# A change to a kernel

A Trainium2 kernel in raw Bass. Each change is traced through the code before it is run; then its result is given, and at the end why.

## The inputs

From the reference program:

~~~python
D_MODEL = 2048
BATCH = 1
SEQ = 512
DEPTH = 2
N_EVEN = (DEPTH + 1) // 2
N_ODD = DEPTH // 2
RWKV_WIDTH = D_MODEL // 2
RWKV_HEAD = 64
RWKV_HEADS = RWKV_WIDTH // RWKV_HEAD
RWKV_LORA = 64
S5_WIDTH = D_MODEL // 2
S5_GROUP = 16
S5_GROUPS = S5_WIDTH // S5_GROUP
S5_STATE = 64
A_IN = 4 * RWKV_WIDTH + 2 * RWKV_LORA
B_IN = 2 * S5_WIDTH
EVEN_IN = A_IN + B_IN
EVEN_MIX = RWKV_WIDTH + S5_WIDTH
MLA_HEADS = 16
QK_NOPE = 128
QK_ROPE = 64
V_HEAD = 128
Q_LORA = 512
KV_LORA = 512
MLA_WIDTH = MLA_HEADS * V_HEAD
ODD_IN = Q_LORA + KV_LORA + QK_ROPE + MLA_WIDTH
ROPE_BASE = 10000.0
Q_BLOCK = 128
NORM_EPS = 1e-6
LNX_EPS = 64e-5
kernel_name = 'hybrid_rwkv7_s5_mla_trunk'
~~~

The reference program's inputs, by name, type and shape:

~~~text
x: float32 [1, 512, 2048]
c: float32 [1, 2048]
positions: int32 [1, 512]
ev_ada_w: float32 [1, 2048, 6144]
ev_ada_b: float32 [1, 6144]
ev_norm_pre: float32 [1, 2048]
ev_norm_post: float32 [1, 2048]
ev_w_in: float32 [1, 2048, 6272]
ev_mu: float32 [1, 4224]
ev_w0: float32 [1, 1024]
ev_w2: float32 [1, 64, 1024]
ev_a0: float32 [1, 1024]
ev_a2: float32 [1, 64, 1024]
ev_k_k: float32 [1, 1024]
ev_k_a: float32 [1, 1024]
ev_r_k: float32 [1, 1024]
ev_lnx_g: float32 [1, 1024]
ev_lnx_b: float32 [1, 1024]
ev_lam_re: float32 [1, 64, 64]
ev_lam_im: float32 [1, 64, 64]
ev_log_dt: float32 [1, 64]
ev_b_re: float32 [1, 64, 64, 16]
ev_b_im: float32 [1, 64, 64, 16]
ev_c_re: float32 [1, 64, 16, 64]
ev_c_im: float32 [1, 64, 16, 64]
ev_d: float32 [1, 1024]
ev_glu_w: float32 [1, 1024, 1024]
ev_glu_b: float32 [1, 1024]
ev_w_out: float32 [1, 2048, 2048]
od_ada_w: float32 [1, 2048, 6144]
od_ada_b: float32 [1, 6144]
od_norm_pre: float32 [1, 2048]
od_norm_post: float32 [1, 2048]
od_w_in: float32 [1, 2048, 3136]
od_q_norm: float32 [1, 512]
od_w_q_up: float32 [1, 512, 3072]
od_kv_norm: float32 [1, 512]
od_w_kv_up: float32 [1, 512, 4096]
od_w_out: float32 [1, 2048, 2048]
~~~

## The kernel

This version passes the check below. Parts that the changes do not touch are left out, as marked.

~~~python
import concourse.bass as bass
from concourse import mybir
from contextlib import ExitStack
import numpy as np
F32 = mybir.dt.float32
F32R = mybir.dt.float32r
ALU = mybir.AluOpType
ACT = mybir.ActivationFunctionType
AX = mybir.AxisListType
P = 128
D = 2048
L = 512
# ... lines 13 to 32 left out
LNX_EPS = 64e-5
# ... lines 34 to 44 left out
VECTORS = (("c", 16), ("mu", 33), ("pre0", 16), ("ab0", 32), ("w0", 8), ("a0", 8),
           ("kk", 8), ("ka", 8), ("rk", 8), ("lnxg", 8), ("lnxb", 8), ("glub", 8),
# ... lines 47 to 51 left out
class Chain:
    def __init__(self, eng, sem):
        self.eng, self.sem, self.base, self.n = eng, sem, 0, 0
# ... lines 55 to 59 left out
    def wait(self):
        self.eng.wait_ge(self.sem, self.base + self.n)
    def enter(self, i, per, first=0):
        self.saved, self.per = self.base + self.n, per
        self.base, self.n = i * per + (self.saved - first * per), 0
# ... lines 65 to 67 left out
class Banks:
# ... lines 69 to 76 left out
    def copies(self, key):
        who = self.engine(key)
        return [k for k, r in self.jobs if r == who].index(key) + 1
    def total(self, who):
        return sum(r == who for _, r in self.jobs)
# ... lines 82 to 86 left out
def rwkv_jobs():
# ... lines 88 to 93 left out
    for u in range(2):
        jobs.add(("bonus", u), "dve")
# ... lines 96 to 114 left out
    for x in ("mean", "var"):
# ... lines 116 to 154 left out
def trunk(nc, A, out):
    ctx = ExitStack()
    with ctx:
# ... lines 158 to 169 left out
        def sem(name):
            return ctx.enter_context(nc.semaphore(name))
# ... lines 172 to 224 left out
        bonus = two("bonus", [P, L])
# ... lines 226 to 231 left out
        kn, sq, root = two("kn", [P, L]), two("sq", [P, L]), two("root", [P, L])
# ... lines 233 to 237 left out
        rj = rwkv_jobs()
        y_t = [k_t[u][:, 0:4, :].rearrange("p c s -> p (c s)") for u in range(2)]
# ... lines 240 to 283 left out
        cq = sb("cq", [P, 8, L])
        ktmp = sb("ktmp", [P, L])
        pos = sb("pos", [P, L], mybir.dt.int32)
        r1, r2, rms_kv = sb("r1", [P, L]), sb("r2", [P, L]), sb("rms_kv", [P, L])
        assert top[0] <= keep + 80 * 1024
        top[0] = here
        probs = [sb(f"probs{a}", [P, TT, L]) for a in range(2)]
        qn, qp, key9 = ([sb(f"{n}{a}", [P, L]) for a in range(2)] for n in ("qn", "qp", "key"))
        v9 = sb("v9", [P, TT, 2 * P])
        assert top[0] <= keep + 80 * 1024
        top[0] = keep + 144 * 1024
        pt9 = [sb(f"pt9{n}", [P, L]) for n in range(2)]
        neg_tri = sb("neg_tri", [P, P])
        stat = sb("stat", [P, 3, 8])
        aj = attention_jobs()
        mix_tiles = y6[:, :, :].rearrange("p a (b t) -> p (a b) t", t=L)
        ps = [ctx.enter_context(nc.psum_tensor(f"ps{i}", [P, 512], F32)) for i in range(8)]
        def col(name, i, n=1):
            o = COLS[name][0]
            return cols[:, o + i:o + i + n]
        def rcol(name, i, j=0, step=1, rows=slice(0, P)):
            o, n = COLS[name]
            return cols[rows, o:o + n // step * step].rearrange("p (a b) -> p a b", b=step)[:, i, j:j + 1]
        raw_full = [sem(f"raw_full{s}") for s in range(2)]
        hi_ready, lo_ready, piece_used = sem("hi_ready"), sem("lo_ready"), sem("piece_used")
        phase_over = sem("phase_over")
        dve_chain, act_chain = sem("dve_chain"), sem("act_chain")
        cols_in, ident_in, x_in, gb_in, gp1_in = (sem(n) for n in (
            "cols_in", "ident_in", "x_in", "gb_in", "gp1_in"))
        consts_set, csilu_set = sem("consts_set"), sem("csilu_set")
        ada1_full = [sem(f"ada1_full{s}") for s in range(A_SLOTS)]
        ada2_full = [sem(f"ada2_full{s}") for s in range(2)]
        ada1_used, ada2_used = sem("ada1_used"), sem("ada2_used")
        acc_ready, mod_sums, mod_ready = sem("acc_ready"), sem("mod_sums"), sem("mod_ready")
        x_normed, x_turned, z_scaled = sem("x_normed"), sem("x_turned"), sem("z_scaled")
        z_ready, root_done = sem("z_ready"), sem("root_done")
        proj_out = sem("proj_out")
        mixed = sem("mixed")
        res_stored = [sem(f"res_stored{s}") for s in range(2)]
        u_stored = [sem(f"u_stored{s}") for s in range(2)]
        mask_in = sem("mask_in")
        pair_in, sg_in = ([sem(f"{n}{u}") for u in range(2)] for n in ("pair_in", "sg_in"))
# ... lines 326 to 337 stand in the diff
        s_job, s_act = sem("s_job"), sem("s_act")
        s5_angle, s5_sine, s5_mag = sem("s5_angle"), sem("s5_sine"), sem("s5_mag")
        w_ready, x_ready, w3_in = sem("w_ready"), sem("x_ready"), [sem(f"w3_in{n}") for n in range(2)]
        gy_stored, gy_in, sgt_in = sem("gy_stored"), sem("gy_in"), [sem(f"sgt_in{s}") for s in range(2)]
        gy_split, glu_out, glu_mixed = sem("gy_split"), sem("glu_out"), sem("glu_mixed")
        mix_in, mix_split, out_read, h_in = (sem(n) for n in ("mix_in", "mix_split", "out_read", "h_in"))
        h_ready, h_stored = sem("h_ready"), sem("h_stored")
        rope_in, angle, rope_sine = sem("rope_in"), sem("angle"), sem("rope_sine")
        in1_read, key_rotated, key_folded = (sem(n) for n in (
            "in1_read", "key_rotated", "key_folded"))
        c_squared, c_summed, c_root, c_split = (sem(n) for n in (
            "c_squared", "c_summed", "c_root", "c_split"))
        a_job, a_act, a_dve = sem("a_job"), sem("a_act"), sem("a_dve")
        max_ready, probs_ready, o_ready, o_read = (sem(n) for n in (
            "max_ready", "probs_ready", "o_ready", "o_read"))
        block = ctx.enter_context(nc.Block())
        def load_piece(sp, k, n):
            s = n % 2
            if isinstance(k, int) and k == 0 and n < 2:
                pass
            else:
                sp.wait_ge(hi_ready, k * 2 + (n - 1))
                sp.wait_ge(lo_ready, k * 2 + (n - 1))
            sp.dma_start(raw[s][:, :], A["ws"][k + n // 2, s]).then_inc(raw_full[s], 16)
        def split_hi(act, k, n):
            s = n % 2
            act.wait_ge(raw_full[s], k * 16 + (n // 2 + 1) * 16)
            if not (isinstance(k, int) and k == 0 and n < 2):
                act.wait_ge(piece_used, k * 2 + (n - 1))
            act.activation(whi[s][:, :], raw[s][:, :], ACT.Copy).then_inc(hi_ready, 1)
        def split_lo(pool, k, n):
            s = n % 2
            pool.wait_ge(hi_ready, k * 2 + (n + 1))
            pool.tensor_tensor(wlo[s][:, :], raw[s][:, :], whi[s][:, :].bitcast(F32),
                               ALU.subtract).then_inc(lo_ready, 1)
        def piece_ready(pe, k, n):
            pe.wait_ge(hi_ready, k * 2 + (n + 1))
            pe.wait_ge(lo_ready, k * 2 + (n + 1))
        def over(eng, n):
            eng.drain().then_inc(phase_over, 1)
            eng.wait_ge(phase_over, 3 * n)
        def ada1_piece(k, n):
# ... lines 380 to 387 left out
        def _(sp):
# ... lines 389 to 437 left out
            def store_pair(k):
                for u in range(2):
                    sp.wait_ge(y_ready, k * 2 + (u + 3))
# ... lines 441 to 447 left out
            with sp.Fori(0, FT // 2 - 1) as k:
                sp.wait_ge(r_job, k * len(rj.jobs) + rj.number(("rate", 1)))
                for u in range(2):
                    load_lora(k + 1, u)
                sp.wait_ge(v_blocks, k * 4 + 4)
                sp.wait_ge(r_dve, k * rj.total("dve") + (1 + rj.copies(("bonus", 1))))
# ... lines 454 to 490 left out
            load_piece(sp, 0, P_GLU + 2)
            load_piece(sp, 0, P_GLU + 3)
            for n in range(2, 4):
                load_piece(sp, 0, P_GLU + 2 + n)
                sp.wait_ge(glu_mixed, n - 1)
                sp.dma_start(sgt[n % 2][:, :, :], sgate_d[n].rearrange("j p t -> p j t"))\
                  .then_inc(sgt_in[n % 2], 16)
            sp.wait_ge(glu_mixed, 4)
            sp.dma_start(x6[:, :, :], A["x"].rearrange("(a p) d -> p a d", p=P)).then_inc(h_in, 16)
            with sp.Fori(0, 8) as k:
                load_piece(sp, k, P_OUT0 + 2)
                load_piece(sp, k, P_OUT0 + 3)
            sp.wait_ge(h_ready, 1)
            sp.dma_start(h1_d.rearrange("(a p) d -> p a d", p=P), x6[:, :, :]).then_inc(h_stored, 16)
            sp.wait_ge(phase_over, 3 * 6)
            sp.wait_ge(h_stored, 16)
            sp.dma_start(pos[:, :], A["pos"].partition_broadcast(P)).then_inc(rope_in, 16)
            sp.dma_start(rope_c[:, :], A["rope_c"]).then_inc(rope_in, 16)
            sp.dma_start(fold[:, :], A["fold"]).then_inc(rope_in, 16)
            sp.dma_start(neg_tri[:, :], A["neg_tri"]).then_inc(rope_in, 16)
            load_piece(sp, 0, P_IN1 + 2)
            with sp.Fori(0, 12) as k:
                load_piece(sp, k, P_IN1 + 3)
                load_piece(sp, k, P_IN1 + 4)
            with sp.Fori(0, 8) as k:
                load_piece(sp, k, P_UP + 2)
                load_piece(sp, k, P_UP + 3)
            sp.wait_ge(mix_split, 2 * KT)
            sp.dma_start(x6[:, :, :], h1_d.rearrange("(a p) d -> p a d", p=P)).then_inc(h_in, 16)
            with sp.Fori(0, 7) as k:
                load_piece(sp, k, P_OUT1 + 2)
                load_piece(sp, k, P_OUT1 + 3)
            sp.wait_ge(h_ready, 2)
            sp.dma_start(out[0].rearrange("(a p) d -> p a d", p=P), x6[:, :, :]).then_inc(h_stored, 16)
            sp.wait_ge(h_stored, 32)
        @block.gpsimd
        def _(pool):
            pool.memset(ones[:, :], 1.0).then_inc(consts_set, 1)
            with pool.Fori(0, P_GLU // 2) as k:
                split_lo(pool, k, 0)
                split_lo(pool, k, 1)
            split_lo(pool, P_GLU // 2, 0)
# ... lines 533 to 542 stand in the diff
                    pool.tensor_tensor(sg[u][:, :], y_t[u], sg[u][:, :], ALU.mult).then_inc(y_ready, 1)
            split_lo(pool, P_GLU // 2, 1)
            with pool.Fori(P_GLU // 2 + 1, N_PIECES // 2) as k:
                split_lo(pool, k, 0)
                split_lo(pool, k, 1)
        @block.scalar
        def _(act):
            ch = Chain(act, act_chain)
            act.wait_ge(cols_in, 16)
            act.activation(csilu[:, :], col("c", 0, 16), ACT.Silu).then_inc(csilu_set, 1)
            def norm_stage(layer, xt, ztmp, squares):
                if layer == 0:
                    act.wait_ge(x_in, 16)
                else:
                    act.wait_ge(h_ready, 1)
                for t in range(TT):
                    ch(act.activation(squares[t], xt[:, t, :], ACT.Square, accum_out=small[:, t:t + 1]))
                ch.wait()
                act.activation(small[:, 4:8], small[:, 0:4], ACT.Sqrt, bias=EPS,
                               scale=1.0 / D).then_inc(root_done, 1)
                act.wait_ge(mod_ready, 2 * layer + 1)
                for k in range(KT):
                    act.wait_ge(x_turned, KT * layer + k + 1)
                    if k >= 2:
                        act.wait_ge(z_ready, KT * layer + k - 1)
                    act.activation(ztmp[:, k % 2, :], ps[2 + k % 2][:, :], ACT.Identity,
                                   bias=modc[layer][:, k:k + 1],
                                   scale=modc[layer][:, 16 + k:17 + k]).then_inc(z_scaled, 1)
            norm_stage(0, xt, ztmp, [w[:, :] for w in (*whi, *wlo)])
            split_hi(act, 0, 0)
            over(act, 1)
            split_hi(act, 0, 1)
            act.wait_ge(piece_used, 1)
            act.activation(shift[:, 0, 1:257], ps[7][:, 0:256], ACT.Copy).then_inc(proj_out, 1)
            act.activation(shift[:, 0, 257:], ps[7][:, 256:], ACT.Copy).then_inc(proj_out, 1)
            split_hi(act, 0, 2)
            act.wait_ge(mixed, 1)
            act.activation(lo_in[0:64, :], lo_in[0:64, :], ACT.Tanh)
            def copy_group(k, u):
                split_hi(act, k * 2, 2 * u + 3)
                split_hi(act, k * 2, 2 * u + 4)
                act.wait_ge(piece_used, k * 4 + (2 * u + 3))
# ... lines 585 to 587 left out
            def store_group(k, u, silu):
                act.wait_ge(mixed, k * 2 + (u + 2))
                if silu:
                    ch(act.activation(res[u][:, :, :], res[u][:, :, :], ACT.Silu))
                    ch.wait()
                act.dma_start(mixed_d[k * 2 + u].rearrange("j p t -> p j t"),
                              res[u][:, :, :]).then_inc(res_stored[u], 16)
            with act.Fori(0, 6) as k:
                ch.enter(k, 2)
                for u in range(2):
                    copy_group(k, u)
                    store_group(k, u, False)
                ch.leave(6)
            with act.Fori(6, 8) as k:
                ch.enter(k, 4, 6)
                for u in range(2):
                    copy_group(k, u)
                    store_group(k, u, True)
                ch.leave(2)
            def u_group(k, u, first):
                split_hi(act, k * 2, 2 * u + 3)
                split_hi(act, k * 2, 2 * u + 4)
                act.wait_ge(piece_used, k * 4 + (2 * u + 3))
                if not first:
                    act.wait_ge(u_stored[u], (k - 8) * 16)
                for t in range(TT):
                    o = act.activation(ures[u][:, t, :], ps[4 - 4 * u + t][:, 0:256], ACT.Copy)
                    if t < TT - 1:
                        ch(o)
                o.then_inc(proj_out, 1)
                ch.wait()
                act.wait_ge(proj_out, k * 2 + (u + 3))
                act.dma_start(u_d.rearrange("(a p) (g w) -> g p a w", p=P, w=256)[(k - 8) * 2 + u],
                              ures[u][:, :, :]).then_inc(u_stored[u], 16)
            for k in range(8, 10):
                for u in range(2):
                    u_group(k, u, k == 8)
            for k in range(10, 12):
                for u in range(2):
                    if k * 4 + 2 * u + 4 < P_GLU:
                        split_hi(act, k * 2, 2 * u + 3)
                        split_hi(act, k * 2, 2 * u + 4)
                    act.wait_ge(piece_used, k * 4 + (2 * u + 3))
                    act.wait_ge(res_stored[u], 16 * (k - 2))
                    ch(act.activation(res[u][:, 0, :], ps[4 + 2 * u][:, :], ACT.Silu))
                    act.activation(res[u][:, 1, :], ps[5 + 2 * u][:, :], ACT.Silu).then_inc(proj_out, 1)
                    ch.wait()
                    act.wait_ge(proj_out, k * 2 + (u + 3))
                    act.dma_start(sgate_d[(k - 10) * 2 + u].rearrange("j p t -> p j t"),
                                  res[u][:, :, :]).then_inc(res_stored[u], 16)
            over(act, 2)
# ... lines 639 to 645 stand in the diff
                for u in range(2):
                    act.wait_ge(pair_in[u], k * 32 + 32)
                    act.activation(sq[u][:, :], rkv[u][:, 1, :], ACT.Square,
                                   scale=rcol("kk", k, u, 2)).then_inc(key_squared, 1)
                for u in range(2):
                    b = job(("decay", u))
                    act.activation(cum[u][:, :], b[:, :], ACT.Sigmoid,
                                   bias=rcol("w0", k, u, 2)).then_inc(r_act, 1)
                    b = job(("rate", u))
                    act.activation(rate[u][:, :], b[:, :], ACT.Sigmoid,
                                   bias=rcol("a0", k, u, 2)).then_inc(r_act, 1)
                for u in range(2):
                    for h in range(2):
                        act.activation(
                            v_d[u][64 * h:64 * h + 64, :, 64 * h:64 * h + 64],
                            rkv[u][64 * h:64 * h + 64, 2, :].rearrange("p (c t) -> p c t", c=NC),
# ... lines 662 to 668 stand in the diff
                        "p (c t) -> p c t", c=NC), ACT.Exp, scale=-DECAY))
                    act.activation(shrink[u][:, :], cum[u][:, :], ACT.Exp, scale=DECAY)\
                       .then_inc(exp_done, 1)
                act.wait_ge(y_ready, k * 2 + 2)
                for u in range(2):
                    for x, to in (("b", b_t), ("k", k_t), ("v", v_t)):
                        for c in range(0, NC, 4):
# ... lines 676 to 681 stand in the diff
                            b = job((x, c, u))
                            act.activation(wu[u][:, n, :], b[:, 0:P], ACT.Copy).then_inc(r_act, 1)
                for u in range(2):
                    act.wait_ge(y_centred, k * 2 + (u + 1))
# ... lines 686 to 693 stand in the diff
            act.activation(e1[0][:, :], lam[:, 2, :], ACT.Exp).then_inc(s5_mag, 1)
            act.wait_ge(s5_angle, 1)
            act.activation(e1[3][:, :], e1[1][:, :], ACT.Exp).then_inc(s5_mag, 1)
            act.activation(pt1[:, :, :], pw_re[:, :, :], ACT.Exp).then_inc(s5_mag, 1)
            act.activation(mag8[:, :], mag8[:, :], ACT.Exp).then_inc(s5_mag, 1)
            act.activation(e1[4][:, :], e1[2][:, :], ACT.Sin, scale=SAFE_TURN).then_inc(s5_sine, 1)
            act.activation(e1[5][:, :], e1[2][:, :], ACT.Sin, scale=SAFE_TURN / 2).then_inc(s5_sine, 1)
            act.activation(pt2[:, :, :], pw_im[:, :, :], ACT.Sin, scale=SAFE_TURN / 2).then_inc(s5_sine, 1)
            act.wait_ge(s5_sine, 3)
            act.activation(pw_im[:, :, :], pw_im[:, :, :], ACT.Sin, scale=SAFE_TURN).then_inc(s5_sine, 1)
            def job5(turn, key):
                act.wait_ge(s_job, s5_count(turn, key))
                return ps[S5_JOBS[key]]
            def group_u(k, n):
                act.wait_ge(ucm_in, k * 32 + (16 * n + 16))
                act.activation(ugm[:, :, :].rearrange("c g (j p) -> c j g p", j=T8),
                               ucm[:, :, :].rearrange("c j (g p) -> c j g p", g=GB),
                               ACT.Copy).then_inc(u_grouped, 1)
            def sines(k, n):
                act.wait_ge(s5_angle, k * 2 + (n + 2))
                ch(act.activation(cosc[n][:, :, :], turn5[:, :, :], ACT.Sin, scale=SAFE_TURN / 2))
                act.activation(sinc[n][:, :, :], turn5[:, :, :], ACT.Sin, scale=SAFE_TURN)\
                   .then_inc(s5_sine, 1)
            def front5(turn, n):
                p = job5(turn, "uc")
                act.activation(uc[n][:, :, :].rearrange("p g c -> p (g c)"), p[:, :],
                               ACT.Copy).then_inc(s_act, 1)
                for m in range(2):
                    p = job5(turn, f"wv{m}")
                    act.activation(wv[n][:, 4 * m:4 * m + 4, :].rearrange("p g c -> p (g c)"), p[:, :],
                                   ACT.Copy).then_inc(s_act, 1)
            def turn5_act(turn, b, f, g):
                p = job5(turn, "v")
                act.activation(vin[:, :, :].rearrange("p g c -> p (g c)"), p[:, :], ACT.Copy).then_inc(s_act, 1)
                if f:
                    front5(turn, f[1])
                for m in range(2):
                    p = job5(turn, f"y{m}")
                    act.activation(
                        ycm[:, :, 64 * m:64 * m + 64].rearrange("c j (g p) -> c j g p", p=GP),
                        p[0:C8, :].rearrange("c (g j p) -> c j g p", g=4, p=GP), ACT.Copy).then_inc(s_act, 1)
                if g:
# ... lines 736 to 752 left out
            def act_turn(turn, b, f, g):
                if not isinstance(turn, int) and turn[1] == 0:
                    ch.enter(turn[0], 2, 1)
# ... lines 756 to 763 left out
            for n in range(4):
# ... lines 765 to 768 left out
                ch(act.activation(gsig[u][:, 0, :], ps[2 * u][:, :], ACT.Sigmoid, bias=col("glub", 2 * n)))
                act.activation(gsig[u][:, 1, :], ps[2 * u + 1][:, :], ACT.Sigmoid,
                               bias=col("glub", 2 * n + 1)).then_inc(glu_out, 1)
# ... lines 772 to 782 left out
            def out_stage(layer):
                act.wait_ge(mix_split, KT * (layer + 1))
                act.sem_inc(out_read, 2)
                with act.Fori(0, 3) as k:
                    ch.enter(k, 6)
# ... lines 788 to 793 left out
                ch.wait()
# ... lines 795 to 797 left out
                ch.wait()
                act.activation(small[:, 4:8], small[:, 0:4], ACT.Sqrt, bias=EPS,
                               scale=1.0 / D).then_inc(root_done, 1)
# ... lines 801 to 806 left out
            act.activation(r2[:, :], r1[:, :], ACT.Sin, scale=SAFE_TURN / 2).then_inc(rope_sine, 1)
            act.wait_ge(rope_sine, 1)
            act.activation(r1[:, :], r1[:, :], ACT.Sin, scale=SAFE_TURN).then_inc(rope_sine, 1)
            for h in range(3):
                split_hi(act, 0, P_IN1 + h)
            act.sem_inc(in1_read, 2)
# ... lines 813 to 818 left out
            with act.Fori(0, 2) as k:
                ch.enter(k, 2)
# ... lines 821 to 824 left out
            with act.Fori(0, 4) as k:
                ch.enter(k, 2)
# ... lines 827 to 836 left out
            for n, to in enumerate((ktmp, rms_kv)):
                act.activation(to[:, :], ps[6 + n][:, :], ACT.Sqrt, bias=EPS, scale=1.0 / 512)\
                   .then_inc(c_root, 1)
            act.wait_ge(c_split, 8)
            act.sem_inc(a_act, aj.total("act"))
            with act.Fori(0, H // 2) as k:
# ... lines 843 to 855 left out
                for a in range(2):
                    for b in range(TT):
# ... lines 858 to 860 left out
                        act.activation(probs[a][:, b, 0:w], p[:, 0:w], ACT.Exp, scale=SCALE,
                                       bias=stat[:, 0, i:i + 1],
# ... lines 863 to 867 left out
        def _(pe):
# ... lines 869 to 948 left out
            with pe.Fori(0, FT // 2) as k:
                def has_read(*keys):
                    for who, count in (("dve", r_dve), ("act", r_act)):
                        counts = [1 + rj.copies(x) for x in keys if rj.engine(x) == who]
                        if counts:
                            pe.wait_ge(count, k * rj.total(who) + max(counts))
                def bank(key, *needs):
                    old = rj.before(key)
                    has_read(*needs, *([] if old is None else [old]))
                    return ps[rj.bank(key)]
                def mm(out_ap, a, b, start, stop):
                    return pe.matmul(out_ap, a, b, start=start, stop=stop)
                pe.wait_ge(r_act, k * rj.total("act") + 1)
                pe.wait_ge(r_dve, k * rj.total("dve") + 1)
# ... lines 963 to 971 left out
                for u in range(2):
                    b = bank(("bonus", u))
                    pe.wait_ge(bonus_in, k * 2 + (u + 1))
                    mm(b[:, :], blk1[:, :], bonus[u][:, :], True, True).then_inc(r_job, 1)
                    for x, src in (("b", b_d), ("k", k_d)):
                        for c in range(0, NC, 2):
                            b = bank(("pairs", x, u, c))
                            pe.wait_ge(operands, k * 2 + (u + 1))
# ... lines 980 to 983 left out
                    for x, src in (("b", b_d), ("k", k_d), ("v", v_d)):
                        for c in range(0, NC, 4):
                            b = bank(("turn", x, u, c))
                            if x == "v":
                                pe.wait_ge(v_blocks, k * 4 + (2 * u + 2))
# ... lines 989 to 1016 left out
                for c in range(NC):
                    old, new = c % 2, (c + 1) % 2
                    for u in range(2):
# ... lines 1020 to 1024 left out
                        else:
                            pe.wait_ge(state_zero, k * 2 + 8)
# ... lines 1027 to 1046 left out
                for u in range(2):
                    b = bank(("mean", u))
                    pe.wait_ge(y_copied, k * 2 + (u + 1))
                    mm(b[:, :], blk1[:, :], y_t[u], True, True).then_inc(r_job, 1)
                for u in range(2):
                    b = bank(("var", u))
# ... lines 1053 to 1173 left out
            with pe.Fori(0, H // 2) as k:
                def read9(*keys):
                    for who, count in (("dve", a_dve), ("act", a_act)):
                        turn = aj.total(who)
                        counts = [turn + aj.copies(x) for x in keys if aj.engine(x) == who]
                        if counts:
                            pe.wait_ge(count, k * turn + max(counts))
                def bank9(key, *needs):
                    old, counts = aj.before(key), {"dve": [], "act": []}
                    for x in (*needs, *([old] if old else [])):
                        counts[aj.engine(x)].append(aj.total(aj.engine(x)) + aj.copies(x))
                    if old is None:
                        x = aj.jobs[aj.number(key) - 1 - len(aj.banks)][0]
                        counts[aj.engine(x)].append(aj.copies(x))
                    for who, count in (("dve", a_dve), ("act", a_act)):
                        if counts[who]:
                            pe.wait_ge(count, k * aj.total(who) + max(counts[who]))
# ... lines 1191 to 1262 left out
        def _(dve):
# ... lines 1264 to 1266 left out
            ch.wait()
# ... lines 1268 to 1293 left out
            def finish_columns(layer):
                m = modc[layer]
                ch(dve.tensor_tensor(m[:, :], ps[0][:, 0:32], col(f"ab{layer}", 0, 32), ALU.add))
                ch.wait()
                ch(dve.scalar_tensor_tensor(m[:, 16:32], m[:, 16:32], 1.0, col(f"pre{layer}", 0, 16),
                                            ALU.add, ALU.mult))
                ch.wait()
            def finish_gate(layer):
# ... lines 1302 to 1307 left out
                ch.wait()
                ch(dve.tensor_tensor(gp[layer][:, :], gp[layer][:, :], post_b[:, :], ALU.mult))
                ch.wait()
            def norm_x(layer, xt):
                dve.wait_ge(root_done, 2 * layer + 1)
                ch(dve.reciprocal(small[:, 8:12], small[:, 4:8]))
                ch.wait()
# ... lines 1315 to 1319 left out
                ch.wait()
                o.then_inc(x_normed, 1)
            def split_z(layer, ztmp):
                for k in range(KT):
                    dve.wait_ge(z_scaled, KT * layer + k + 1)
                    ch(dve.tensor_copy(zh[:, k, :], ztmp[:, k % 2, :]))
                    ch.wait()
# ... lines 1327 to 1333 left out
            dve.sem_inc(acc_ready, 1)
            dve.wait_ge(mod_sums, 1)
            finish_columns(0)
            dve.sem_inc(mod_ready, 1)
# ... lines 1338 to 1341 left out
            ch.wait()
            def mix(j, out_ap, mu, o_inc=None):
                ch(dve.tensor_tensor(out_ap, shift[:, j, 0:L], shift[:, j, 1:], ALU.subtract))
                ch.wait()
# ... lines 1346 to 1349 left out
            def mix_group(k, u, first):
# ... lines 1351 to 1353 left out
                ch(mix(0, res[u][:, 0, :], rcol("mu", k, 2 * u, 4)))
                mix(1, res[u][:, 1, :], rcol("mu", k, 2 * u + 1, 4)).then_inc(mixed, 1)
            for k in range(2):
                for u in range(2):
                    add_ada2(k, u, 4)
                    if k == 1 and u == 1:
                        dve.wait_ge(ada2_used, KT)
                        dve.sem_inc(acc_ready, 1)
                    mix_group(k, u, k == 0)
            dve.wait_ge(mod_sums, 2)
            finish_gate(0)
            dve.sem_inc(mod_ready, 1)
            ch(dve.memset(acc[:, :, :], 0.0))
            ch.wait()
            with dve.Fori(2, 8) as k:
                ch.enter(k, 6, 2)
                for u in range(2):
                    add_ada2(k, u, 3)
                    mix_group(k, u, False)
                ch.leave(6)
            with dve.Fori(8, 10) as k:
                for u in range(2):
                    add_ada2(k, u, 3)
            dve.wait_ge(ada2_used, 4 * KT)
            dve.sem_inc(acc_ready, 1)
            dve.wait_ge(mod_sums, 3)
            finish_columns(1)
            finish_gate(1)
            dve.sem_inc(mod_ready, 1)
            over(dve, 2)
            for u in range(2):
                for b in (b_d, k_d, v_d):
                    dve.memset(b[u][:, :, :], 0.0).then_inc(state_zero, 1)
                ch(dve.memset(ra[u][:, :, :], 0.0))
                ch(dve.memset(grow[u][:, :, 0:1], 1.0))
            ch.wait()
            dve.wait_ge(state_zero, 6)
            dve.wait_ge(mask_in, 64)
            def rwkv_turn(k):
                def read(key):
                    dve.wait_ge(r_job, k * len(rj.jobs) + rj.number(key))
                    return ps[rj.bank(key)]
# ... lines 1396 to 1401 stand in the diff
                    ch.wait()
                    dve.sem_inc(norm_max, 1)
                    dve.sem_inc(r_dve, 1)
                for u in range(2):
                    dve.wait_ge(r_act, k * rj.total("act") + 1 + rj.copies(("decay", u)))
                    dve.tensor_tensor_scan(cum[u][:, :], starts[:, :], cum[u][:, :], 0.0,
                                           ALU.mult, ALU.add).then_inc(cum_done, 1)
                for u in range(2):
                    r, key, v = (rkv[u][:, n, :] for n in range(3))
# ... lines 1411 to 1417 stand in the diff
                    ch(dve.scalar_tensor_tensor(kn[u][:, :], key, rcol("kk", k, u, 2),
                                                root[u][:, :], ALU.mult, ALU.mult))
                    ch(dve.scalar_tensor_tensor(kp[u][:, :], bv[u][:, :], 1.0, key,
                                                ALU.add, ALU.mult))
                    ch.wait()
                    ch(dve.scalar_tensor_tensor(bonus[u][:, :], r, rcol("rk", k, u, 2),
                                                kp[u][:, :], ALU.mult, ALU.mult))
                    ch(dve.tensor_tensor(bv[u][:, :], kn[u][:, :], rate[u][:, :], ALU.mult))
                    ch.wait()
                    dve.sem_inc(bonus_in, 1)
                    dve.wait_ge(exp_done, k * 2 + (u + 1))
                    ch(dve.tensor_tensor(ra[u][:, :, 0:CH], chunks(rkv[u][:, 0, :]),
                                         grow[u][:, :, 1:], ALU.mult))
                    for h in range(2):
                        rows, blk = slice(64 * h, 64 * h + 64), slice(64 * h, 64 * h + 64)
                        ch(dve.scalar_tensor_tensor(
                            ra[u][rows, :, CH + 64 * h:CH + 64 * h + 64], chunks(kn[u][rows, :]),
                            -1.0, grow[u][rows, :, 0:CH], ALU.mult, ALU.mult))
                        ch(dve.tensor_tensor(b_d[u][rows, :, blk], chunks(bv[u][rows, :]),
                                             chunks(shrink[u][rows, :]), ALU.mult))
                        ch(dve.tensor_tensor(k_d[u][rows, :, blk], chunks(kp[u][rows, :]),
                                             chunks(shrink[u][rows, :]), ALU.mult))
                    ch.wait()
                    dve.sem_inc(operands, 1)
                for u in range(2):
                    b = read(("bonus", u))
                    dve.tensor_tensor(bonus[u][:, :], b[:, :], rkv[u][:, 2, :], ALU.mult)\
                       .then_inc(r_dve, 1)
                    for x, to in (("b", rb), ("k", rk)):
                        for c in range(0, NC, 2):
                            b = read(("pairs", x, u, c))
                            dve.tensor_tensor(
                                to[u][:, c:c + 2, :], b[:, 0:384].rearrange("p (c s) -> p c s", c=2),
                                tri[:, :].unsqueeze(1).broadcast_to((P, 2, 3 * CH)), ALU.mult)\
                               .then_inc(r_dve, 1)
                quad = lambda b: b[:, :].rearrange("p (c s) -> p c s", c=4)
                eye = ident[:, :].unsqueeze(1).broadcast_to((P, 4, P))
                for u in range(2):
                    for c in range(0, NC, 4):
                        b = read(("at", 0, u, c))
                        over_4 = lambda m: m.unsqueeze(1).broadcast_to((P, 4, P))
                        t, t_t = inv[u][:, c:c + 4, :], inv_t[u][:, c:c + 4, :]
                        ch(dve.tensor_tensor(t, quad(b), over_4(corner[:, 0, :]), ALU.mult))
                        ch(dve.tensor_tensor(t_t, rb[u][:, c:c + 4, CH:], over_4(corner[:, LEVELS, :]),
                                             ALU.mult))
                        ch.wait()
                        ch(dve.tensor_tensor(t, t, eye, ALU.add))
                        ch(dve.tensor_tensor(t_t, t_t, eye, ALU.add))
                        ch.wait()
                        dve.sem_inc(r_dve, 1)
                for n in range(1, LEVELS):
                    for u in range(2):
                        for c in range(0, NC, 4):
                            b = read(("at", n, u, c))
                            dve.tensor_tensor(
                                at_inv[u][:, c:c + 4, :], quad(b),
                                corner[:, n, :].unsqueeze(1).broadcast_to((P, 4, P)), ALU.mult)\
                               .then_inc(r_dve, 1)
                    for u in range(2):
                        for c in range(0, NC, 4):
                            for x, to in (("inv", inv), ("invT", inv_t)) if n < LEVELS - 1 else \
                                    (("invT", inv_t),):
                                b = read((x, n, u, c))
                                t = to[u][:, c:c + 4, :]
                                dve.tensor_tensor(t, quad(b), t, ALU.add).then_inc(r_dve, 1)
                for c in range(NC):
                    for u in range(2):
                        b = read(("s", c, u))
                        dve.tensor_scalar(state[u][:, (c + 1) % 2, :], b[:, 0:P],
                                          grow[u][:, c, CH:], None, ALU.mult).then_inc(r_dve, 1)
                for u in range(2):
                    dve.wait_ge(y_out, k * 2 + (u + 1))
                    dve.tensor_copy(y_t[u], ps[6 + u][:, :]).then_inc(y_copied, 1)
                for u in range(2):
                    b = read(("mean", u))
                    ch(dve.scalar_tensor_tensor(y_t[u], b[:, :], -1.0 / HN, y_t[u],
                                                ALU.mult, ALU.add))
                    ch.wait()
                    dve.sem_inc(r_dve, 1)
# ... lines 1497 to 1509 stand in the diff
            def do(ins):
                ch(ins)
                ch.wait()
            def tt(o, a, b, op):
                do(dve.tensor_tensor(o, a, b, op))
            def ts(o, a, s1, op0, s2=None, op1=ALU.bypass):
                do(dve.tensor_scalar(o, a, s1, s2, op0, op1))
            def fraction(x, tmp):
                ts(tmp, x, MAGIC, ALU.add)
                ts(tmp, tmp, -MAGIC, ALU.add)
                tt(x, x, tmp, ALU.subtract)
            def to_turns(x, tmp):
                ts(tmp, x, 1.0 / TURN, ALU.mult, MAGIC, ALU.add)
                ts(tmp, tmp, -MAGIC, ALU.add)
                do(dve.scalar_tensor_tensor(x, tmp, -TURN_A, x, ALU.mult, ALU.add))
                do(dve.scalar_tensor_tensor(x, tmp, -TURN_B, x, ALU.mult, ALU.add))
                ts(x, x, 1.0 / TURN, ALU.mult, 0.5, ALU.min)
                ts(x, x, -0.5, ALU.max)
            e = [x[:, :] for x in e1]
            lam_re, lam_im = lam[:, 0, :], lam[:, 1, :]
            over_g = lambda ap: ap.unsqueeze(1).broadcast_to((P, NP, G))
            powers = expo[:, :].unsqueeze(2).broadcast_to((P, NP, G))
            dve.wait_ge(s5_in, 16 * 7)
            for n in range(2):
                do(dve.memset(kpad[n][:, :, :], 0.0))
            do(dve.memset(xst[:, :, 0:1], 0.0))
            dve.wait_ge(s5_mag, 1)
            tt(e[1], lam_re, e[0], ALU.mult)
            tt(e[2], lam_im, e[0], ALU.mult)
            to_turns(e[2], e[6])
            tt(pw_re[:, :, :], over_g(e[1]), powers, ALU.mult)
            tt(pw_im[:, :, :], over_g(e[2]), powers, ALU.mult)
            fraction(pw_im[:, :, :], pt2[:, :, :])
            ts(mag8[:, :], e[1], float(T8), ALU.mult)
            ts(turn8[:, :], e[2], float(T8), ALU.mult)
            fraction(turn8[:, :], e[6])
            dve.sem_inc(s5_angle, 1)
            dve.wait_ge(s5_mag, 4)
            dve.wait_ge(s5_sine, 4)
            tt(pt2[:, :, :], pt2[:, :, :], pt2[:, :, :], ALU.mult)
            ts(pt2[:, :, :], pt2[:, :, :], -2.0, ALU.mult, 1.0, ALU.add)
# ... lines 1551 to 1560 left out
            do(dve.reciprocal(e[6], e[6]))
# ... lines 1562 to 1580 left out
            def tables(turn, k, n):
# ... lines 1582 to 1586 left out
                dve.sem_inc(s5_angle, 1)
# ... lines 1588 to 1592 left out
                def outer(o, first, powers_n, one, two):
# ... lines 1594 to 1601 left out
                    ch.wait()
# ... lines 1603 to 1609 left out
            def response(turn, k, n):
# ... lines 1611 to 1617 left out
                ch.wait()
                do(dve.tensor_tensor(kpad[n][:, :, P:P + GP], kpad[n][:, :, P:P + GP],
                                     t5f[0:GP, :, :], ALU.add))
                dve.sem_inc(kpad_ready, 1)
# ... lines 1622 to 1627 left out
            def state5(turn, k, n):
# ... lines 1629 to 1633 left out
                ch.wait()
# ... lines 1635 to 1637 left out
                dve.sem_inc(x_ready, 1)
# ... lines 1639 to 1642 left out
                ch.wait()
                do(dve.tensor_tensor(xst[:, :, 1:], t5b[:, :, 0:C8 - 1], t5a[:, :, 0:C8 - 1],
                                     ALU.subtract))
                dve.sem_inc(x_ready, 1)
            def dve_turn(turn, b, f, g):
                if not isinstance(turn, int) and turn[1] == 0:
                    ch.enter(turn[0], 2 * 30, 1)
# ... lines 1650 to 1661 left out
            def split_tiles(first, n, tile, done):
                for i in range(n):
                    ch(dve.tensor_copy(zh[:, first + i, :], tile(i)))
                    ch.wait()
# ... lines 1666 to 1681 left out
            def add_residual(layer):
                dve.wait_ge(root_done, 2 * layer + 2)
                ch(dve.reciprocal(small[:, 8:12], small[:, 4:8]))
                ch.wait()
# ... lines 1686 to 1691 left out
                ch.wait()
                dve.sem_inc(h_ready, 1)
# ... lines 1694 to 1703 left out
            dve.sem_inc(angle, 1)
# ... lines 1705 to 1714 left out
            for r in (ktmp, rms_kv):
                do(dve.reciprocal(r[:, :], r[:, :]))
# ... lines 1717 to 1724 left out
            dve.sem_inc(a_dve, aj.total("dve"))
            dve.sem_inc(o_read, 2)
            def attention_turn(k):
# ... lines 1728 to 1733 left out
                for i in range(10):
                    if i < 8:
# ... lines 1736 to 1740 left out
                        dve.sem_inc(max_ready, 1)
                    if i >= 2:
                        n = i - 2
                        a, b = divmod(n, TT)
                        dve.wait_ge(a_act, k * aj.total("act") + (aj.total("act") + aj.copies(("s", a, b))))
                        do(dve.reciprocal(stat[:, 2, n:n + 1], stat[:, 1, n:n + 1]))
# ... lines 1747 to 1759 left out
            with dve.Fori(0, H // 2) as k:
                ch.enter(k, 24)
# ... lines 1762 to 1768 left out
def arrange(i):
# ... lines 1770 to 1800 left out
    vec = {"c": f("c")[0], "mu": f("ev_mu")[0], "pre0": f("ev_norm_pre")[0],
           "ab0": f("ev_ada_b")[0, :2 * D], "w0": f("ev_w0")[0], "a0": f("ev_a0")[0],
           "kk": f("ev_k_k")[0], "ka": f("ev_k_a")[0], "rk": f("ev_r_k")[0],
           "lnxg": f("ev_lnx_g")[0], "lnxb": f("ev_lnx_b")[0], "glub": f("ev_glu_b")[0],
# ... lines 1805 to 1863 left out
~~~

## The check

Each version is built for the chip and then run in the instruction-level simulator with its race detector on. The run must end, and the outputs must be finite and agree with the reference within bounds. A version can fail by a data race, a semaphore race, a deadlock, NaN or inf, wrong values, a read of memory that it has not written, or a refusal by the build. The simulator fills memory that was never written with NaN and refuses most reads of bytes that still belong to an earlier tile. The race detector takes semaphore waits and drains, with what follows from them, as order. Queue order serves between TensorE's matmuls and transposes, except in the row-tile case below; on another engine it does not order a compute instruction's write after an earlier compute instruction's read, whatever the distance. It also counts as data races, when nothing orders them, two engines on one PSUM bank and 32-partition quadrant, reads included; two matmuls from different row tiles of one tiling mode into one bank and quadrant; and two Pool instructions in which different Q7 cores both read or both write the same 16 partitions, the cores being counted from each operand's start partition. A wait on an engine's compute instruction covers its earlier compute instructions. Most reads of SBUF or PSUM bytes last written under another tensor's name are refused, padding included.

## Change 1, to the kernel above

~~~diff
--- before.py
+++ after.py
@@ -326,12 +326,12 @@
         r_job, r_dve, r_act = sem("r_job"), sem("r_dve"), sem("r_act")
         key_squared, cum_done, exp_done, norm_max = (sem(n) for n in (
             "key_squared", "cum_done", "exp_done", "norm_max"))
-        norm_root, bonus_in, operands, v_blocks, state_zero = (sem(n) for n in (
-            "norm_root", "bonus_in", "operands", "v_blocks", "state_zero"))
+        norm_root, bonus_ready, bonus_in, operands, v_blocks, state_zero = (sem(n) for n in (
+            "norm_root", "bonus_ready", "bonus_in", "operands", "v_blocks", "state_zero"))
         y_out, y_centred, y_squared, y_root = (sem(n) for n in (
             "y_out", "y_centred", "y_squared", "y_root"))
-        y_ready, y_copied, y_normed, y_scaled, y_summed = (sem(n) for n in (
-            "y_ready", "y_copied", "y_normed", "y_scaled", "y_summed"))
+        y_ready, y_copied, y_normed, y_summed = (sem(n) for n in (
+            "y_ready", "y_copied", "y_normed", "y_summed"))
         mix_stored = sem("mix_stored")
         s5_in, ucm_in, kpad_ready, u_grouped = (sem(n) for n in (
             "s5_in", "ucm_in", "kpad_ready", "u_grouped"))
@@ -533,10 +533,8 @@
             pool.sem_inc(y_ready, 2)
             with pool.Fori(0, FT // 2) as k:
                 for u in range(2):
-                    pool.wait_ge(y_normed, k * 2 + (u + 1))
-                    pool.tensor_scalar(y_t[u], y_t[u], rcol("lnxg", k, u, 2), rcol("lnxb", k, u, 2),
-                                       ALU.mult, ALU.add).then_inc(y_scaled, 1)
-                    pool.wait_ge(y_scaled, k * 2 + (u + 1))
+                    pool.wait_ge(bonus_ready, k * 2 + (u + 1))
+                    pool.wait_ge(y_normed, k * 2 + (u + 3))
                     pool.tensor_tensor(y_t[u], y_t[u], bonus[u][:, :], ALU.add).then_inc(y_summed, 1)
                     pool.wait_ge(y_summed, k * 2 + (u + 1))
                     pool.wait_ge(sg_in[u], k * 16 + 16)
@@ -639,7 +637,7 @@
             act.wait_ge(state_zero, 6)
             act.sem_inc(r_act, 1)
             with act.Fori(0, FT // 2) as k:
-                ch.enter(k, 2)
+                ch.enter(k, 4)
                 def job(key):
                     act.wait_ge(r_job, k * len(rj.jobs) + rj.number(key))
                     return ps[rj.bank(key)]
@@ -662,7 +660,11 @@
                             ACT.Copy).then_inc(v_blocks, 1)
                 for u in range(2):
                     act.wait_ge(norm_max, k * 2 + (u + 1))
-                    act.activation(root[u][:, :], root[u][:, :], ACT.Sqrt).then_inc(norm_root, 1)
+                    ch(act.activation(root[u][:, :], root[u][:, :], ACT.Ln))
+                ch.wait()
+                for u in range(2):
+                    act.activation(root[u][:, :], root[u][:, :], ACT.Exp, scale=-0.5)\
+                       .then_inc(norm_root, 1)
                 for u in range(2):
                     act.wait_ge(cum_done, k * 2 + (u + 1))
                     ch(act.activation(grow[u][:, :, 1:], cum[u][:, :].rearrange(
@@ -676,6 +678,10 @@
                             b = job(("turn", x, u, c))
                             act.activation(to[u][:, c:c + 4, :].rearrange("p c s -> p (c s)"),
                                            b[:, :], ACT.Copy).then_inc(r_act, 1)
+                for u in range(2):
+                    act.wait_ge(r_dve, k * rj.total("dve") + (1 + rj.copies(("bonus", u))))
+                    act.activation(bonus[u][:, :], bonus[u][:, :], ACT.Identity,
+                                   bias=rcol("lnxb", k, u, 2)).then_inc(bonus_ready, 1)
                 for c in range(NC):
                     for n, x in enumerate("wu"):
                         for u in range(2):
@@ -686,8 +692,12 @@
                     act.activation(sq[u][:, :], y_t[u], ACT.Square).then_inc(y_squared, 1)
                 for u in range(2):
                     b = job(("var", u))
-                    act.activation(root[u][:, :], b[:, :], ACT.Sqrt, bias=LNX_EPS,
+                    act.activation(root[u][:, :], b[:, :], ACT.Ln, bias=LNX_EPS,
                                    scale=1.0 / HN).then_inc(r_act, 1)
+                act.wait_ge(r_act, k * rj.total("act") + (1 + rj.copies(("var", 1))))
+                for u in range(2):
+                    act.activation(root[u][:, :], root[u][:, :], ACT.Exp, scale=-0.5)\
+                       .then_inc(y_root, 1)
                 ch.leave(FT // 2)
             over(act, 3)
             act.wait_ge(s5_in, 16 * 7)
@@ -1396,6 +1406,7 @@
                 chunks = lambda ap: ap.rearrange("p (c t) -> p c t", c=NC)
                 for u in range(2):
                     dve.memset(state[u][:, 0, :], 0.0).then_inc(state_zero, 1)
+                dve.wait_ge(y_normed, k * 2 + 2)
                 for u in range(2):
                     b = read(("norm", u))
                     ch(dve.tensor_scalar(root[u][:, :], b[:, :], 1e-24, None, ALU.max))
@@ -1411,7 +1422,6 @@
                     dve.wait_ge(y_ready, k * 2 + 2)
                     dve.wait_ge(norm_root, k * 2 + (u + 1))
                     dve.wait_ge(r_act, k * rj.total("act") + 1 + rj.copies(("rate", u)))
-                    ch(dve.reciprocal(root[u][:, :], root[u][:, :]))
                     ch(dve.tensor_scalar(bv[u][:, :], rate[u][:, :], -1.0, rcol("ka", k, u, 2),
                                          ALU.add, ALU.mult))
                     ch.wait()
@@ -1497,13 +1507,13 @@
                     dve.sem_inc(y_centred, 1)
                 for u in range(2):
                     y = y_t[u]
-                    dve.wait_ge(r_act, k * rj.total("act") + 1 + rj.copies(("var", u)))
-                    ch(dve.reciprocal(root[u][:, :], root[u][:, :]))
-                    ch.wait()
-                    dve.tensor_tensor(y, y, root[u][:, :], ALU.mult).then_inc(y_normed, 1)
+                    dve.wait_ge(y_root, k * 2 + (u + 1))
+                    dve.scalar_tensor_tensor(y, y, rcol("lnxg", k, u, 2), root[u][:, :],
+                                             ALU.mult, ALU.mult).then_inc(y_normed, 1)
             dve.sem_inc(r_dve, 1)
+            dve.sem_inc(y_normed, 2)
             with dve.Fori(0, FT // 2) as k:
-                ch.enter(k, 48)
+                ch.enter(k, 44)
                 rwkv_turn(k)
                 ch.leave(FT // 2)
             over(dve, 3)
~~~

### Trace

1. Hunks in order.
 - Semaphores: `bonus_ready` is added and `y_scaled` dropped. `y_root` was already created.
 - Pool: the `tensor_scalar` by `lnxg`/`lnxb` goes. Pool now waits for `bonus_ready` and for `y_normed` at `k * 2 + (u + 3)`.
 - ScalarE: `ch.enter(k, 2)` becomes 4.
 - ScalarE: `Sqrt` on `root` becomes `Ln`, a chain wait, then `Exp` with scale -0.5.
 - ScalarE: a new `Identity` adds `lnxb` into `bonus[u]`.
 - ScalarE: the `var` `Sqrt` becomes `Ln`, a wait on `r_act`, then `Exp` incrementing `y_root`.
 - VectorE: a wait on `y_normed` at the turn's head. Both reciprocals go, and one `scalar_tensor_tensor` applies `lnxg` and `root`.
 - VectorE: `sem_inc(y_normed, 2)` before the loop, and `enter` goes from 48 to 44.

2. Semaphore names. One is added and one removed, so the total is unchanged. The printed uses of `y_scaled` were only the two Pool lines. `y_root` has no other printed use, so it starts this loop at 0 as far as the print shows.

3. ScalarE chain count. Per turn the `ch` calls are two `Ln` and two `grow` exponentials, which makes 4. `shrink`, the sigmoids and the copies carry `then_inc` instead. The first `ch.wait()` asks for base + 2, which is both `Ln`. At k=0 that is saved+2, at k=3 saved+14. The count agrees.

4. VectorE chain count. Per turn:
 - norm max 2, `bv` 2, `kn` and `kp` 4, `bonus` and `bv` 4, `ra` 2
 - six inside `h` for each u, 12 in all, which gives 26
 - the `at` level 0 block, four per (u, c) over 2 × 2 with NC = 8, 16 in all, which gives 42
 - mean 2, which gives 44

 The old 48 included four reciprocals. The number 44 agrees.

5. `y_normed` values. The preset is 2. At k=0 the head wait asks 2 and passes. The two `scalar_tensor_tensor` bring it to 3 and 4; Pool asks 3 and 4. At k=1 the head asks 4, and Pool asks 5 and 6. At k=3 the head asks 8, and Pool asks 9 and 10. Could the preset and an instruction's increment meet one wait in either order? The head wait for 2 stands between them on the same engine, and later increments come from VectorE alone, in order. No ambiguity.

6. Does the new head wait order the `root` rewrite? `ch(dve.tensor_scalar(root[u]...ALU.max))` at turn k writes what the previous turn's `scalar_tensor_tensor` read. Waiting for k*2+2 covers both u of turn k-1. ScalarE's previous `Exp` on `root` was already awaited by `y_root`. Closed for write-after-read and write-after-write.

7. `root`, first half. VectorE writes the max, waits on its chain, then increments `norm_max`. ScalarE waits `norm_max` k*2+(u+1) and writes `Ln` in place. `ch.wait()` orders `Exp` after both, and `norm_root` rises by 2 per turn. VectorE waits for k*2+(u+1) before `kn` reads `root`. Is the `ch.wait()` that followed the reciprocal lost? The `bv` chain wait remains before `kn` and `kp`, and `kp` needs `bv` only. Values: the smallest input 1e-24 gives ln near -55.3 and exp near 1e12, the same as the old 1/sqrt, and finite.

8. `root`, second half. `Ln` reads the `var` bank with scale 1/HN and the same `LNX_EPS` bias the `Sqrt` had, so a bias constant is no new need. The argument is a mean square plus a positive number. The wait is `k * total + (1 + copies(("var", 1)))`, where the preset `act.sem_inc(r_act, 1)` supplies the 1. It is met only after the second `Ln`, which covers the first. Then `Exp` raises `y_root` to k*2+1 and k*2+2, matching VectorE's `k * 2 + (u + 1)`. The r_act total per turn is unchanged, because `Exp` does not touch it, so PE's bank waits keep their meaning.

9. Could `Ln` for `var` overwrite `root` while VectorE still reads it for `kn`? The `kn` reads are chained and awaited before `sem_inc(bonus_in, 1)`. PE waits for that, and its `var` matmul comes later. ScalarE then waits on `r_job` for `var`. Ordered. ScalarE's own earlier `Exp` on `root` is behind the same path through `norm_root`.

10. `bonus`, the riskiest new access. VectorE writes `bonus`; PE reads it after `bonus_in`; VectorE reads the bank after `r_job` and writes `bonus * v` with `then_inc(r_dve, 1)`. ScalarE waits `r_dve` at `k * total + (1 + copies(("bonus", u)))`, the same form SP uses. The in-place `Identity` with a [P,1] bias follows, and Pool reads after `bonus_ready` k*2+(u+1). Next turn VectorE rewrites `bonus` only after `dve.wait_ge(y_ready, k * 2 + 2)`. With Pool's preset of 2, that needs both Pool products of turn k-1, which follow `y_summed`. Ordered on all sides.

11. Does the new ScalarE wait close a cycle? It stands after all `turn` copies. PE issues bonus and pairs of each u before that u's `turn`. VectorE reads the bonus and pairs banks before the `at` stage, and none of that needs the later `w`/`u` copies. By the time ScalarE has seen the last `turn`, PE has issued both bonus matmuls, and VectorE reaches bonus 1 without the later `w`/`u` copies. No cycle.

12. Pool and `y_t`. VectorE's `scalar_tensor_tensor` rewrites `y` after ScalarE's `Square` read it, ordered through `y_squared`, PE's `var`, `Ln` and `y_root`. PE's mean read is awaited by VectorE's `read(("mean", u))`. Pool waits for `y_normed` and then adds in place, and `y_summed` still guards the product. The dropped `y_scaled` wait guarded only the dropped write. `lnxg` keeps its column indexing, with both tensor inputs starting at partition 0.

13. Arithmetic. The old form was (y·r·g + b) + bonus and the new one is y·g·r + (bonus + b). Only rounding differs. The Trainium skill says a function outside the active set yields garbage, but that loads are placed before each activation needing one, and that one set holds both exp and ln. It also gives a limit of 8 sets per NEFF; the functions printed (Silu, Tanh, Sigmoid, Sqrt, Sin, Exp, Ln and fillers) need no more than that.

14. Weighing. No unordered access, miscounted wait or cycle was found. The riskiest new access is ScalarE's in-place write of `bonus[u]`, closed by `bonus_ready` towards Pool and by `dve.wait_ge(y_ready, k * 2 + 2)` towards the next turn. A small residue remains in the accuracy of Ln followed by Exp. The forecast is that the check passes.

Verdict before the run: it passes the check (chance of passing: 88 in 100).

### Result

The version passed the check.

## Why change 1 passed

A near version failed with a data race:

~~~text
RaceCondition: Single-core race (core 0)
WRITE(root0_122) without proper synchronization with prior op READ(root0_122) which is DVE instruction #368, but this WRITE is only synchronized with DVE instructions through #367.
[cut]
~~~

From that version to this one:

~~~diff
--- before.py
+++ after.py
@@ -535,5 +535,5 @@
                 for u in range(2):
                     pool.wait_ge(bonus_ready, k * 2 + (u + 1))
-                    pool.wait_ge(y_normed, k * 2 + (u + 1))
+                    pool.wait_ge(y_normed, k * 2 + (u + 3))
                     pool.tensor_tensor(y_t[u], y_t[u], bonus[u][:, :], ALU.add).then_inc(y_summed, 1)
                     pool.wait_ge(y_summed, k * 2 + (u + 1))
@@ -1407,4 +1407,5 @@
                 for u in range(2):
                     dve.memset(state[u][:, 0, :], 0.0).then_inc(state_zero, 1)
+                dve.wait_ge(y_normed, k * 2 + 2)
                 for u in range(2):
                     b = read(("norm", u))
@@ -1511,4 +1512,5 @@
                                              ALU.mult, ALU.mult).then_inc(y_normed, 1)
             dve.sem_inc(r_dve, 1)
+            dve.sem_inc(y_normed, 2)
             with dve.Fori(0, FT // 2) as k:
                 ch.enter(k, 44)
~~~

The weak place is `root[u]`, which each turn uses twice. At the end of a turn VectorE reads it in `dve.scalar_tensor_tensor(y, y, rcol("lnxg", k, u, 2), root[u][:, :],`. At the head of the next turn VectorE overwrites it in `ch(dve.tensor_scalar(root[u][:, :], b[:, :], 1e-24, None, ALU.max))`. Both are on one queue, and by the check's stated rule queue order there does not order a write after an earlier read.

`dve.wait_ge(y_normed, k * 2 + 2)` closes it. With `dve.sem_inc(y_normed, 2)` before the loop, the wait is met at once for k=0; at k=1 it needs 4, which is both reads of turn 0. Pool's count moves to `k * 2 + (u + 3)` to match.

The near version lacked these three edits. Its message names a WRITE of `root0_122` against a READ by DVE instruction #368, with the write synchronized only through #367. The write is not named, but the printed lines leave only the next turn's `tensor_scalar` on `root[0]`, directly after the added wait: ScalarE's next write, the `Ln`, waits for `norm_max`, which follows that instruction's `ch.wait()`.

In the kernel before the change, `ch(dve.reciprocal(root[u][:, :], root[u][:, :]))` and `ch.wait()` for u=1 stood after the last read of `root[0]`, and a wait on an engine's compute instruction covers its earlier compute instructions, so that read was covered. The last read of `root[1]` is covered by the `ch.wait()` after the next turn's rewrite of `root[0]`, in every version. Dropping the reciprocals took away the first cover only, which is why the message names `root0`.

The trace in hindsight. The forecast was right. Step 6 decided it: it set the rewrite of `root` against the previous turn's read and closed it with the new wait; step 5 recounted the values that make the wait work (2, 4 and 8 at k=0, 1 and 3). Step 14 named `bonus[u]` as the riskiest new access; the near version failed on `root`, which step 6 had closed.



Steps 9 and 11 rest partly on left-out TensorE lines: the `norm` and `var` matmuls, and the order of the `at` stage. Step 12 calls `y_squared` the link to the `var` matmul, whose wait is also left out. The pass settles these for the check, and the accuracy doubt of step 14; nothing on a chip was run.

To carry over. When a loop reuses one buffer within a turn and a rewrite of its last reader drops or moves instructions, check that the next turn's first write is ordered after that last read by a wait that covers it or an explicit drain, even on the same non-TensorE engine, and recount every other waiter if the semaphore gains a preset.
